# A change to a kernel

A Trainium2 kernel in raw Bass. Each change is traced through the code before it is run; then its result is given, and at the end why.

## The inputs

From the reference program:

~~~python
D_MODEL = 1024
BATCH = 1
SEQ = 512
DEPTH = 2
CHUNK = 64
Q_BLOCK = 128
EPS = 1e-6
GDN_WIDTH = D_MODEL // 2
GDN_HEAD_DIM = 128
GDN_HEADS = GDN_WIDTH // GDN_HEAD_DIM
CONV_K = 4
FOX_WIDTH = D_MODEL - GDN_WIDTH
FOX_HEAD_DIM = 64
FOX_HEADS = FOX_WIDTH // FOX_HEAD_DIM
MEM_TOKENS = 256
MEM_HEADS = 4
MEM_HEAD_DIM = D_MODEL // MEM_HEADS
PEER_HEADS = 8
PEER_KEYS = 128
PEER_EXPERTS = PEER_KEYS * PEER_KEYS
PEER_QDIM = 256
PEER_HALF = PEER_QDIM // 2
PEER_TOPK = 16
PEER_TOKEN_BLOCK = 128
IN_COLS = 3 * GDN_WIDTH + GDN_WIDTH + 2 * GDN_HEADS + 3 * FOX_WIDTH + FOX_HEADS
kernel_name = "hybrid_gdn_fox_peer_trunk"
_drawn_inputs = setup_inputs
def setup_inputs(seed: int = 0) -> dict:
    key = jax.random.key(seed)
    ks = jax.random.split(key, 26)
    nrm = jax.random.normal
    D = D_MODEL
    def gain(k, n):
        return 1.0 + 0.02 * nrm(k, (DEPTH, n), jnp.float32)
    dt = jnp.exp(jax.random.uniform(ks[5], (DEPTH, GDN_HEADS), jnp.float32,
                                    minval=np.log(1e-3), maxval=np.log(1e-1)))
    return {
        "x": nrm(ks[0], (BATCH, SEQ, D), jnp.float32),
        "mem": nrm(ks[1], (BATCH, MEM_TOKENS, D), jnp.float32),
        "mix_norm": gain(ks[2], D),
        "w_in": nrm(ks[3], (DEPTH, D, IN_COLS), jnp.float32) * D ** -0.5,
        "conv_w": nrm(ks[4], (DEPTH, CONV_K, 1, 3 * GDN_WIDTH), jnp.float32) * CONV_K ** -0.5,
        "a_log": jnp.log(jax.random.uniform(ks[6], (DEPTH, GDN_HEADS), jnp.float32, minval=1.0, maxval=16.0)),
        "dt_bias": dt + jnp.log(-jnp.expm1(-dt)),
        "gdn_out_norm": gain(ks[7], GDN_HEAD_DIM),
        "fox_q_norm": gain(ks[8], FOX_HEAD_DIM),
        "fox_k_norm": gain(ks[9], FOX_HEAD_DIM),
        "fox_f_bias": 2.0 + 0.5 * nrm(ks[10], (DEPTH, FOX_HEADS), jnp.float32),
        "w_out": nrm(ks[11], (DEPTH, D, D), jnp.float32) * D ** -0.5,
        "xattn_norm": gain(ks[12], D),
        "mem_norm": gain(ks[13], D),
        "w_mq": nrm(ks[14], (DEPTH, D, D), jnp.float32) * D ** -0.5,
        "w_mkv": nrm(ks[15], (DEPTH, D, 2 * D), jnp.float32) * D ** -0.5,
        "mq_norm": gain(ks[16], MEM_HEAD_DIM),
        "mk_norm": gain(ks[17], MEM_HEAD_DIM),
        "w_mo": nrm(ks[18], (DEPTH, D, D), jnp.float32) * D ** -0.5,
        "ffn_norm": gain(ks[19], D),
        "w_pq": nrm(ks[20], (DEPTH, D, PEER_HEADS * PEER_QDIM), jnp.float32) * D ** -0.5,
        "sub_keys": nrm(ks[21], (DEPTH, 2, PEER_HEADS, PEER_KEYS, PEER_HALF), jnp.float32) * PEER_HALF ** -0.5,
        "expert_u": nrm(ks[22], (DEPTH, PEER_EXPERTS, D), jnp.float32) * D ** -0.5,
        "expert_v": nrm(ks[23], (DEPTH, PEER_EXPERTS, D), jnp.float32) * PEER_HEADS ** -0.5,
    }
def setup_inputs(seed=0):
    import zlib
    import numpy as np
    out = dict(_drawn_inputs(seed))
    spreads = {}
    factors = {'xattn_norm': 3.627, 'mem_norm': 3.042, 'mq_norm': 3.55, 'mk_norm': 3.547}
    for name, (base, spread) in spreads.items():
        noise = np.random.default_rng([zlib.crc32(name.encode()), seed]).standard_normal(out[name].shape)
        drawn = base * np.exp(spread * noise) if base else spread * noise
        out[name] = __import__('jax').numpy.asarray(drawn.astype(out[name].dtype))
    for name, factor in factors.items():
        out[name] = (out[name] * factor).astype(out[name].dtype)
    return out
~~~

## The kernel

This version passes the check below. Parts that the changes do not touch are left out, as marked.

~~~python
import concourse.bass as bass
import numpy as np
from concourse import mybir
from contextlib import ExitStack
P = 128
D = 1024
SEQ = 512
DEPTH = 2
NT = SEQ // P
DC = D // P
CH = 64
GH = 4
# ... lines 13 to 17 left out
PH = 8
TOPK = 16
CONV_K = 4
NEXP_HI = 128
EPS = 1e-6
N_PAIRS = 11
PAIR_VS, PAIR_OUT, PAIR_MQ, PAIR_MK, PAIR_MV, PAIR_MO, PAIR_PQ = 3, 4, 5, 6, 7, 8, 9
WCHUNKS = 4
NEG = -1e30
# ... lines 27 to 34 stand in the diff
PC = {}
_at = 0
for _name, _n in (("mix", DC), ("xattn", DC), ("mem", DC), ("ffn", DC), ("conv", 12 * CONV_K), ("gdn_out", 1),
                  ("fox_q", 1), ("fox_k", 1), ("mq", 2), ("mk", 2), ("dt", GH), ("a_log", GH), ("f_bias", FH)):
    PC[_name] = _at
    _at += _n
# ... lines 41 to 43 left out
CC = {}
_at = 0
for _name, _n in (("ident", P), ("ones", P), ("tri_chunk", P), ("tri", P), ("strict", P),
                  ("level", LEVELS * P), ("causal", P), ("iota", P), ("row", 2 * NROW - 1), ("row2", 2 * NROW - 2), ("bias", 6)):
# ... lines 48 to 50 left out
def constants():
# ... lines 52 to 57 left out
    put("ident", np.eye(P))
# ... lines 59 to 65 left out
    put("iota", np.broadcast_to(b, (P, P)))
# ... lines 67 to 69 left out
    put("bias", np.broadcast_to(np.array([EPS, 0.0, 0.0, 0.0, 0.0, 0.0]), (P, 6)))
    put_rows = c[0:NROW, CC["bias"]:]
    put_rows[:, 1] = [1.0] * 8 + [1.0 / FD] * 16
    put_rows[:, 2] = [np.log(P ** -0.5)] * 4 + [0.0] * 4 + [np.log(FD ** -0.5)] * 8 + [0.0] * 8
    return c
def trunk_kernel(nc, x, mem, weights, params, consts, keys, expert_u, expert_v, out):
# ... lines 76 to 82 stand in the diff
    with ctx:
        def sb(name, shape, dt=f32):
            return ctx.enter_context(nc.sbuf_tensor(name, shape, dt))
        def sem(name):
            return ctx.enter_context(nc.semaphore(name))
        X = sb("X", [P, NT, D])
# ... lines 89 to 93 left out
        sb("arena", [P, ARENA])
        par = sb("par", [P, NPAR])
        cst = sb("cst", [P, NCONST])
        stats = sb("stats", [P, 256])
        PS = ctx.enter_context(nc.psum_tensor("PS", [P, 8, 512], f32))
        ident = cst[:, CC["ident"]:CC["ident"] + P]
# ... lines 100 to 104 left out
        iota = cst[:, CC["iota"]:CC["iota"] + P]
# ... lines 106 to 118 left out
        def area(name, offset, *dims, dt=f32):
            n = int(np.prod(dims))
            assert offset + n <= ARENA, (name, offset, dims)
            return nc.alloc_sbuf_tensor_at(name, [P, *dims], dt, offset=base + 4 * offset)[:]
        def area_r(name, offset, *dims):
            return area(name, offset, *dims, dt=f32r)
        def along(v, n):
            a = v.shape[1]
            return v.rearrange("p (a o) -> p a o", o=1).to_broadcast([P, a, n])
# ... lines 128 to 174 left out
        nmax = sb("nmax", [P, 32])
        rsum = sb("rsum", [P, 32])
        rinv = sb("rinv", [P, 32])
        crow_all = area("crow_all", 2 * 1024, FH, SEQ)
        fq_hi, fq_lo, fk_hi = (area_r(name, 24 * RW + i * 4 * SEQ, 4, SEQ) for i, name in enumerate(("fq_hi", "fq_lo", "fk_hi")))
        fk_lo = area_r("fk_lo", 24 * RW + 12 * SEQ + NT * 512, 4, SEQ)
        memx = area("memx", 0, MT, D)
        memT = area("memT", 2048, DC, MEM)
        mem_hi, mem_lo = area_r("mem_hi", 16384, DC, MEM), area_r("mem_lo", 2048, DC, MEM)
        qx = area("qx", 4096, DC, SEQ)
        kx = area("kx", 8192, DC, MEM)
        vx = area("vx", 10240, MT, D)
        xtmp = area("xtmp", 12288, 8, 512)
        h_hi, h_lo = area_r("h_hi", 0, DC, SEQ), area_r("h_lo", 4096, DC, SEQ)
# ... lines 189 to 191 left out
        hot_own = area("hot", 8192, 2, 2, HOT * P)
        def hot(t, s):
            return hot_own[:, s] if s < 2 else scores[:, t, (s - 2) * 2 * HOT * P:(s - 1) * 2 * HOT * P].rearrange("p (k n) -> p k n", k=2)
        u_raw = area("u_raw", 10240, 2, DC * P)
        u_hi, u_lo = area_r("u_hi", 12288, 2, DC * P), area_r("u_lo", 14336, 2, DC * P)
        act_ring = area("act_ring", 16384, 2, SEQ)
        picked = area("picked", 17408, 3, P)
        digitf = area("digitf", 17792, 2, P)
        digits = area("digits", 18048, 2, P, dt=u32)
        gstage = area("gstage", 26624, NEXP_HI, P)
        rest = area("rest", 43008, 4, P)
# ... lines 203 to 220 stand in the diff
        w_free = [sem("w_free0"), sem("w_free1")]
        layer_left, cleared, layer_entered = sem("layer_left"), sem("cleared"), sem("layer_entered")
        local = []
        def lsem(name):
            s = sem(name)
            local.append(s)
            return s
        stage_done = lsem("stage_done")
        rstd_ready, hn_ready, transposed, gained = lsem("rstd_ready"), lsem("hn_ready"), lsem("transposed"), lsem("gained")
        pad_zeroed, proj_done, raw_stored, conv_done = lsem("pad_zeroed"), lsem("proj_done"), lsem("raw_stored"), lsem("conv_done")
        softarg, softexp, gate_cols = lsem("softarg"), lsem("softexp"), lsem("gate_cols")
        sq_ready, ss_done, rs_ready, normed = lsem("sq_ready"), lsem("ss_done"), lsem("rs_ready"), lsem("normed")
        cums_done, cums_stored, cols_ready = lsem("cums_done"), lsem("cums_stored"), lsem("cols_ready")
        gb_done, gb_stored = lsem("gb_done"), lsem("gb_stored")
        kq_done, kq_used, diff_ready, decay_ready, mask_ready = (lsem("kq_done"), lsem("kq_used"), lsem("diff_ready"),
                                                                 lsem("decay_ready"), lsem("mask_ready"))
        eg_ready, qd_ready = lsem("eg_ready"), lsem("qd_ready")
        lev_ready, p_done, p_stored = lsem("lev_ready"), lsem("p_done"), lsem("p_stored")
        inv_done, inv_stored = lsem("inv_done"), lsem("inv_stored")
        uw_done = lsem("uw_done")
        ws_done, vnew_ready = lsem("ws_done"), lsem("vnew_ready")
        chunk_done, state_ready, o_stored = lsem("chunk_done"), lsem("state_ready"), lsem("o_stored")
        att_done, max_ready, exp_ready, prob_ready = lsem("att_done"), lsem("max_ready"), lsem("exp_ready"), lsem("prob_ready")
        pt_done, pt_stored, pv_done, o_ready = lsem("pt_done"), lsem("pt_stored"), lsem("pv_done"), lsem("o_ready")
        ot_done, ot_stored = lsem("ot_done"), lsem("ot_stored")
        crow_saved, crow_loaded = lsem("crow_saved"), lsem("crow_loaded")
        fqk_hi_ready = lsem("fqk_hi_ready")
        gemm_done = lsem("gemm_done")
        xg_done, xg_stored = lsem("xg_done"), lsem("xg_stored")
        sc_done, sc_stored = lsem("sc_done"), lsem("sc_stored")
        gate_diff, gate_exp, picks_ready, pickT_done, pickT_stored = (lsem("gate_diff"), lsem("gate_exp"), lsem("picks_ready"),
                                                                      lsem("pickT_done"), lsem("pickT_stored"))
        x_hi_ready, x_lo_ready = lsem("x_hi_ready"), lsem("x_lo_ready")
# ... lines 254 to 259 stand in the diff
        v_loaded = [lsem(f"v_loaded{r}") for r in range(QUAD)]
        gate_loaded = [lsem("gate_loaded0"), lsem("gate_loaded1")]
        saved_loaded = [lsem("saved_loaded0"), lsem("saved_loaded1")]
        uhi_ready, ulo_ready, vhi_ready, vlo_ready = lsem("uhi_ready"), lsem("ulo_ready"), lsem("vhi_ready"), lsem("vlo_ready")
        act_done, gelu_done, wt_ready, whi_ready, wlo_ready = (lsem("act_done"), lsem("gelu_done"), lsem("wt_ready"),
                                                               lsem("whi_ready"), lsem("wlo_ready"))
        tile_used, y_done = lsem("tile_used"), lsem("y_done")
# ... lines 267 to 279 left out
        def _(sp):
            sp.dma_start(X[:], x.rearrange("(t p) d -> p t d", p=P)).then_inc(x_loaded, 16)
            with nc.sync.Fori(0, DEPTH) as l:
                w_layer = weights[bass.ds(l, 1)].rearrange("l q s p n -> (l q) s p n")
                with nc.sync.Fori(0, N_PAIRS) as q:
                    for s in range(2):
                        sp.wait_ge(w_free[s], l * N_PAIRS + q + 1)
                        sp.dma_start(wring[:, s].rearrange("p c n -> p (c n)"),
                                     w_layer[bass.ds(q, 1), s].rearrange("q p n -> (q p) n")).then_inc(w_loaded[s], 16)
                u_layer = expert_u[bass.ds(l, 1)].rearrange("l i p n -> (l i) p n")
                v_layer = expert_v[bass.ds(l, 1)].rearrange("l (i p) n -> p (l i) n", p=P)
                def load_u(n, slot):
                    sp.wait_ge(uhi_ready, n + 1)
                    sp.wait_ge(ulo_ready, n + 1)
                    sp.dma_start(u_raw[:, slot], u_layer[bass.ds(n, 1)].rearrange("i p n -> (i p) n")).then_inc(u_loaded[slot], 16)
                sp.wait_ge(stage_done, 4 * (S_NORM3 + 1))
                with nc.sync.Fori(0, NEXP_HI // 2) as j:
                    for slot in range(2):
                        load_u(j * 2 + slot, slot)
# ... lines 299 to 310 stand in the diff
                for r in range(QUAD):
                    load_v(r, r)
                sp.wait_ge(stage_done, 4 * (S_PICK + 1))
                for slot in range(2):
                    sp.wait_ge(act_saved[slot], 16 * NEXP_HI // 2)
                def load_pair(g, ks):
                    for k in ks:
                        half, r = k // QUAD, k % QUAD
                        if r == 0:
                            sp.wait_ge(wt_ready, g * PAIR + (k + 4))
                            load_gated(g * 2 + half, half)
                        sp.wait_ge(vhi_ready, g * PAIR + (k + 1))
                        sp.wait_ge(vlo_ready, g * PAIR + (k + 1))
                        load_v(g * PAIR + k, r)
                load_pair(0, range(QUAD, PAIR))
                with nc.sync.Fori(1, NEXP_HI // PAIR) as g:
                    load_pair(g, range(PAIR))
                sp.wait_ge(stage_done, 4 * (S_PEER + 1))
                layer_end(sp, l)
            sp.dma_start(out.rearrange("(t p) d -> p t d", p=P), X[:]).then_inc(out_stored, 16)
            sp.wait_ge(out_stored, 16)
        @block.tensor
        def _(pe):
            mm = nc.tensor.matmul
# ... lines 335 to 378 left out
            def row_sums(base, lhsTs, squares):
                for i, lhsT in enumerate(lhsTs):
                    pe.wait_ge(sq_ready, base + i + 1)
                    mm(PS[0:NROW, 0, :], lhsT, squares[:, (base + i) % 2, :], start=i == 0, stop=i == len(lhsTs) - 1).then_inc(ss_done, 1)
# ... lines 383 to 393 left out
            with nc.tensor.Fori(0, DEPTH) as l:
                pe.sem_inc(act_done, 2)
                pe.sem_inc(spread_done, 4)
                pe.sem_inc(w_used, WCHUNKS)
                pe.sem_inc(tile_used, QUAD)
# ... lines 399 to 428 left out
                for h in range(GH):
# ... lines 430 to 432 left out
                    mm(PS[:, bank, :], sel(h, GH), row_T[0:GH, :], start=True, stop=True).then_inc(gb_done, 1)
# ... lines 434 to 586 left out
                for i in range(MH):
                    pe.wait_ge(normed, 20 + i + 1)
                    mm(PS[:, 2 + i % 4, 0:MEM], sel(i, NROW), xtmp[0:NROW, 5, 0:MEM], start=True, stop=True).then_inc(bc_done, 1)
# ... lines 590 to 634 left out
                for t in range(NT):
                    if t >= 2:
                        pe.wait_ge(sc_stored, t - 1)
                    for k in range(16):
                        last = mm(PS[:, 4 * (t % 2) + k // 4, (k % 4) * P:(k % 4 + 1) * P], qp[:, k, t * P:(t + 1) * P], keys_sb[:, k, :],
# ... lines 640 to 642 left out
                def expert_acts(n, slot):
                    pe.wait_ge(uhi_ready, n + 3)
                    pe.wait_ge(ulo_ready, n + 3)
                    pe.wait_ge(gelu_done, n + 1)
                    for c in range(DC):
                        cs = slice(c * P, (c + 1) * P)
                        last = parts_product(PS[:, slot, :], u_hi[:, slot, cs], u_lo[:, slot, cs], h_hi[:, c, :], h_lo[:, c, :],
# ... lines 650 to 668 stand in the diff
                                pe.wait_ge(hot_ready, step + 1)
# ... lines 670 to 676 stand in the diff
                    r = k % QUAD
                    pe.wait_ge(vhi_ready, g * PAIR + (k + 1 + QUAD))
# ... lines 679 to 685 stand in the diff
                        if final:
                            last.then_inc(y_done, 1)
                    if not final:
                        last.then_inc(tile_used, 1)
                n_pairs = NEXP_HI // PAIR
                for k in range(PAIR):
                    expert_values(0, k, k == 0, False)
                with nc.tensor.Fori(1, n_pairs - 1) as g:
                    for k in range(PAIR):
                        expert_values(g, k, False, False)
                for k in range(PAIR):
                    expert_values(n_pairs - 1, k, False, k == PAIR - 1)
# ... lines 698 to 700 left out
        def _(act):
# ... lines 702 to 706 left out
            def rstd(base, tiles):
                cols = slice(base, base + tiles)
                fn(rstd_col[:, cols], ss_col[:, cols], ACT.Ln, bias=eps_col, scale=1.0 / D)
                act.drain()
                fn(rstd_col[:, cols], rstd_col[:, cols], ACT.Exp, bias=zero_col, scale=-0.5).then_inc(rstd_ready, tiles)
# ... lines 712 to 733 left out
            with nc.scalar.Fori(0, DEPTH) as l:
                act.dma_start(par[:], params[bass.ds(l, 1)].rearrange("l p n -> (l p) n")).then_inc(par_loaded, 16)
# ... lines 736 to 739 left out
                act.sem_inc(vhi_ready, QUAD)
# ... lines 741 to 745 left out
                with nc.scalar.Fori(0, PAIR_VS) as q:
                    for s in range(2):
                        split_w(l, q, s, LATE)
                        split_w(l, q + s, 1 - s, EARLY)
                        for m in range(4):
                            b = s * 4 + m
                            act.wait_ge(proj_done, q * 8 + (b + 1))
                            fn(raw[:, bass.ds(q * 8 + b, 1), 3:RW].rearrange("p o n -> p (o n)"), PS[:, b, :], ACT.Copy).then_inc(raw_stored, 1)
# ... lines 754 to 799 left out
                for h in range(GH):
                    if h >= 2:
                        act.wait_ge(qd_ready, h - 1)
                    fn(tmp[:, 6 + h % 2, :], gb[:, h, :], ACT.Exp).then_inc(eg_ready, 1)
# ... lines 804 to 928 left out
                def gelu_saved(n, half_n, slot, first=False):
                    if not first:
                        act.wait_ge(act_saved[slot], half_n * 16)
                    gelu(n, slot)
                    act.wait_ge(gelu_done, n + 3)
                    act.dma_start(acts_dram[bass.ds(n, 1)].rearrange("i p n -> (i p) n"), act_ring[:, slot]).then_inc(act_saved[slot], 16)
                def acts_step(j, slot, first=False, final=False):
                    if not final:
                        split_u(j * 2 + (slot + 2), j + 1, slot)
                    gelu_saved(j * 2 + slot, j, slot, first)
                def gates_store(t, i):
                    n = NEXP_HI // GATE_CHUNKS
                    act.dma_start(gates_dram[t, :, bass.ds(i * n, n), :].rearrange("j i t -> j (i t)"),
                                  gstage[:, bass.ds(i * n, n), :].rearrange("j i t -> j (i t)")).then_inc(gates_out, 16)
                split_u(0, 0, 0)
                split_u(1, 0, 1)
                for t in range(NT):
# ... lines 946 to 966 stand in the diff
                    fn(pickT[:, 0:3, :].rearrange("p k n -> p (k n)"), PS[:, 4, 0:3 * P], ACT.Copy).then_inc(pickT_stored, 1)
                    acts_step(pairs - 1 + j0, 1)
                    if t:
                        act.wait_ge(gates_out, 16 * GATE_CHUNKS * t)
                    def spread_pair(j, final=False):
                        for slot in range(2):
                            acts_step(j + (j0 + pairs), slot, final=final)
                            for m in range(HOTS_PER_U):
                                ring = slot * HOTS_PER_U + m
                                step = j * (2 * HOTS_PER_U) + ring
# ... lines 977 to 983 stand in the diff
                        spread_pair(U_SPREAD // 2 - 1, final=True)
                    act.wait_ge(spread_stored, 2 + (t + 1) * HOTS)
                stage_end(act, l, S_PICK)
                with nc.scalar.Fori(0, NEXP_HI // PAIR) as g:
                    def split_v(k):
                        act.wait_ge(v_loaded[k % QUAD], g * 32 + 16 * (k // QUAD) + 16)
                        act.wait_ge(tile_used, g * PAIR + (k + 1))
                        fn(v_hi[:, k % QUAD, :], v_raw[:, k % QUAD, :], ACT.Copy).then_inc(vhi_ready, 1)
                    def split_gated(k):
                        act.wait_ge(wt_ready, g * PAIR + (k + 9))
                        act.wait_ge(tile_used, g * PAIR + (k + 1))
                        fn(g_hi[:, k % QUAD, :], wt_ring[:, k % 2, :], ACT.Copy).then_inc(whi_ready, 1)
                    for k in range(PAIR):
# ... lines 997 to 1001 left out
        def _(dve):
            v = nc.vector
            def norm(base, src, tiles, gain, dst):
                def evacuate(t):
                    k = base + t
                    dve.wait_ge(transposed, k + 1)
                    for half in range(2):
                        last = v.tensor_tensor(dst[:, 4 * half:4 * half + 4, t * P:(t + 1) * P], heads(2 * (k % 2) + half),
                                               along(par[:, PC[gain] + 4 * half:PC[gain] + 4 * half + 4], P), ALU.mult)
                    last.then_inc(gained, 1)
                for t in range(tiles):
# ... lines 1013 to 1016 left out
                    v.tensor_scalar(hn[:, k % 2, :], src[:, t, :], rstd_col[:, k:k + 1], None, ALU.mult).then_inc(hn_ready, 1)
# ... lines 1018 to 1020 left out
            def add_residual(base):
                for s in range(2):
                    for t in range(NT):
                        dve.wait_ge(gemm_done, base + s * NT + t + 1)
                        xs = X[:, t, s * 512:(s + 1) * 512]
                        v.tensor_tensor(xs, PS[:, s * NT + t, :], xs, ALU.add)
            def norm_items(base, items, apply, buf, between=None):
                for i, item in enumerate(items):
                    if i >= 2:
                        dve.wait_ge(ss_done, base + i - 1)
                    v.tensor_tensor(buf[:, (base + i) % 2, :], item, item, ALU.mult).then_inc(sq_ready, 1)
                if between is not None:
                    between()
                for i in range(len(items)):
                    dve.wait_ge(bc_done, base + i + 1)
                    apply(i, PS[:, 2 + i % 4, :])
            def split_x(x0, dst, src, hi, step=1):
                for i in range(DC // step):
                    cs = slice(i * step, (i + 1) * step)
# ... lines 1040 to 1045 stand in the diff
                dve.sem_inc(wt_ready, PAIR)
                dve.sem_inc(vlo_ready, QUAD)
                dve.sem_inc(wlo_ready, 2)
                norm(0, X, NT, "mix", hT)
                stage_end(dve, l, S_NORM1)
                split_x(XP_MIX, x_lo, hT, x_hi)
                dve.wait_ge(pad_zeroed, 1)
                with v.Fori(0, 12) as m:
                    dve.wait_ge(raw_stored, m + 9)
                    row = raw[:, bass.ds(m, 1), :].rearrange("p o n -> p (o n)")
                    dst = conv[:, bass.ds(m, 1), :].rearrange("p o n -> p (o n)")
                    def tap(j):
                        return par[:, bass.ds(m * CONV_K + PC["conv"] + j, 1)]
                    v.tensor_scalar(dst, row[:, 0:SEQ], tap(0), None, ALU.mult)
                    for j in range(1, CONV_K):
                        dve.drain()
                        last = v.scalar_tensor_tensor(dst, row[:, j:j + SEQ], tap(j), dst, ALU.mult, ALU.add)
# ... lines 1063 to 1066 left out
                v.tensor_tensor(small[:, :, 0:4], small[:, :, 0:4], dtb, ALU.add)
                v.tensor_tensor(small[:, :, 8:16], small[:, :, 8:16], fbb, ALU.add)
                dve.drain()
                v.tensor_scalar(small[:, :, 8:16], small[:, :, 8:16], -1.0, None, ALU.mult)
                dve.drain()
                v.scalar_tensor_tensor(soft[:, :, 0:4], small[:, :, 0:4], -1.0, small[:, :, 0:4], ALU.mult, ALU.max)
                v.scalar_tensor_tensor(soft[:, :, 8:16], small[:, :, 8:16], -1.0, small[:, :, 8:16], ALU.mult, ALU.max)
# ... lines 1074 to 1090 left out
                def apply_qk(i, rs):
                    x_i = qk_items[i]
                    if i < 8:
                        v.tensor_tensor(x_i, x_i, rs, ALU.mult).then_inc(normed, 1)
                    else:
                        v.scalar_tensor_tensor(x_i, x_i, pcol("fox_q" if i < 12 else "fox_k"), rs, ALU.mult, ALU.mult).then_inc(normed, 1)
# ... lines 1097 to 1147 left out
                for n in range(SEQ // CH):
# ... lines 1149 to 1151 left out
                    v.tensor_tensor(v_new[rows, n % 2, :], u_tok[rows, t, :], PS[rows, n % 2, :], ALU.subtract).then_inc(vnew_ready, 1)
# ... lines 1153 to 1161 left out
                def apply_o(i, rs):
                    v.scalar_tensor_tensor(yT[:, i, :], o_T[:, i, :], pcol("gdn_out"), rs, ALU.mult, ALU.mult)
                    dve.drain()
                    v.tensor_tensor(yT[:, i, :], yT[:, i, :], raw[:, 12 + i, 3:RW], ALU.mult).then_inc(normed, 1)
# ... lines 1166 to 1172 left out
                def fox_close(t):
# ... lines 1174 to 1178 left out
                    v.tensor_tensor(tmp[:, 4 + t % 2, :].rearrange("p (h n) -> p h n", n=FD),
                                    PS[:, 4 + t % 2, :].rearrange("p (h n) -> p h n", n=FD),
                                    along(rinv[:, t * FH:(t + 1) * FH], FD), ALU.mult).then_inc(o_ready, 1)
                dve.wait_ge(crow_loaded, 16)
                for i in range(NT * FH):
# ... lines 1184 to 1194 left out
                    v.tensor_reduce(nmax[:, i:i + 1], s_i[:, 0:n], AX.X, ALU.max, negate=True).then_inc(max_ready, 1)
# ... lines 1196 to 1209 left out
                def x_square(i):
# ... lines 1211 to 1215 left out
                    v.tensor_tensor(xtmp[:, 2 * (k % 2):2 * (k % 2) + 2, 0:n], src, src, ALU.mult).then_inc(sq_ready, 1)
# ... lines 1217 to 1227 left out
                def mem_normalise(i):
# ... lines 1229 to 1232 left out
                    v.tensor_scalar(p_i, p_i, rinv[:, i:i + 1], None, ALU.mult).then_inc(prob_ready, 1)
                for i in range(NT * MH):
# ... lines 1235 to 1237 left out
                    v.tensor_scalar(nmax[:, i:i + 1], nmax[:, i:i + 1], (2 * P) ** -0.5, None, ALU.mult).then_inc(max_ready, 1)
# ... lines 1239 to 1245 left out
                norm(2 * NT + MT, X, NT, "ffn", hT)
# ... lines 1247 to 1258 left out
                for t in range(NT):
# ... lines 1260 to 1263 left out
                    for h in range(PH):
                        v.tensor_tensor(cand.rearrange("p (a b) -> p a b", b=TOPK), along(top[:, 2 * h, :], TOPK),
                                        over(top[:, 2 * h + 1, :], TOPK), ALU.add)
                        dve.drain()
                        top16(cand, cand2, best[:, h, :], besti[:, h, :])
                    dve.drain()
# ... lines 1270 to 1277 stand in the diff
                    v.tensor_copy(digitf[:], digits[:])
                    dve.drain()
                    for side in range(2):
                        side_hot = scores[:, t, :].rearrange("p (k a) -> p k a", a=TOPK)
                        v.tensor_tensor(side_hot, along(digitf[:, side, :], TOPK), over(iota[:, 0:TOPK], P), ALU.is_equal)
                        dve.drain()
                        for h in range(PH):
                            v.tensor_tensor(side_hot[:, h * TOPK:(h + 1) * TOPK, :], side_hot[:, h * TOPK:(h + 1) * TOPK, :],
                                            over(topf[:, 2 * h + side, :], TOPK), ALU.mult)
                        dve.drain()
                        v.tensor_reduce(picked[:, side, :], side_hot, AX.X, ALU.add)
                        dve.drain()
                    dve.wait_ge(gate_exp, t + 1)
                    gate = picked[:, 2, :].rearrange("p (h k) -> p h k", k=TOPK)
                    v.tensor_reduce(rsum[:, 0:PH], gate, AX.X, ALU.add)
# ... lines 1293 to 1304 stand in the diff
                                v.tensor_scalar(hot(t, k)[:, 0, es], iota, hi_key, gate_col, ALU.is_equal, ALU.mult)
# ... lines 1306 to 1311 stand in the diff
                        if r == 0:
                            dve.wait_ge(gate_loaded[half], g * 16 + 16)
# ... lines 1314 to 1324 stand in the diff
                        v.tensor_tensor(g_lo[:, k % QUAD, :], wt_ring[:, k % 2, :], g_hi[:, k % QUAD, :].bitcast(f32), ALU.subtract).then_inc(wlo_ready, 1)
# ... lines 1326 to 1340 stand in the diff
        def _(pool):
            g = nc.gpsimd
            pool.wait_ge(const_loaded, 16)
            def split_w(q, s, cols=512):
                for c in range(DC):
                    pool.wait_ge(w_hi_ready, q * (2 * DC) + (s * DC + c + 1))
                    g.tensor_tensor(w_lo[:, c % WCHUNKS, 0:cols], wring[:, s, c, 0:cols], w_hi[:, c % WCHUNKS, 0:cols].bitcast(f32),
                                    ALU.subtract).then_inc(w_lo_ready, 1)
# ... lines 1349 to 1351 left out
            with g.Fori(0, DEPTH) as l:
# ... lines 1353 to 1355 left out
                with g.Fori(0, PAIR_VS) as q:
# ... lines 1357 to 1363 left out
                for t in range(NT):
# ... lines 1365 to 1367 left out
                    g.tensor_tensor(grid(5), over(strict, GH), along(beta[:, cols], P), ALU.mult)
# ... lines 1369 to 1375 left out
                for h in range(GH):
                    pool.wait_ge(eg_ready, h + 1)
                    g.tensor_tensor(qd[:, h, :], conv[:, h, :], tmp[:, 6 + h % 2, :], ALU.mult).then_inc(qd_ready, 1)
                stage_end(pool, l, S_KQ)
                for k in range(4 * LEVELS):
# ... lines 1381 to 1386 left out
                    g.tensor_tensor(tmp[:, k % 2, :].rearrange("p (h n) -> p h n", n=P),
                                    A[:, t, :].rearrange("p (h n) -> p h n", n=P), over(level(k // 4), GH), ALU.mult).then_inc(lev_ready, 1)
# ... lines 1389 to 1392 left out
                for k, pairs in ((S_OUT1, [PAIR_OUT]), (S_NORM2, []), (S_XPROJ, [PAIR_MQ, PAIR_MK, PAIR_MV]), (S_XNORM, []), (S_XATT, []),
                                 (S_OUT2, [PAIR_MO]), (S_NORM3, [])):
                    for q in pairs:
# ... lines 1396 to 1398 left out
                pool.dma_start(keys_sb.rearrange("p k n -> p (k n)"), keys[bass.ds(l, 1)].rearrange("l p n -> (l p) n")).then_inc(keys_loaded, 16)
# ... lines 1400 to 1402 left out
                def split_u(n, slot):
                    pool.wait_ge(uhi_ready, n + 3)
                    g.tensor_tensor(u_lo[:, slot, :], u_raw[:, slot, :], u_hi[:, slot, :].bitcast(f32), ALU.subtract).then_inc(ulo_ready, 1)
                for slot in range(2):
                    split_u(slot, slot)
                stage_end(pool, l, S_PQ)
                with g.Fori(1, NEXP_HI // 2) as j:
# ... lines 1410 to 1415 stand in the diff
                for s in local:
                    pool.sem_clear(s)
                pool.sem_inc(cleared, 1)
def kernel(**inputs):
    import numpy as _np
# ... lines 1421 to 1428 left out
    for l in range(DEPTH):
        w = a["w_in"][l]
        small = _np.zeros((D, 512), w.dtype)
# ... lines 1432 to 1460 left out
~~~

## The check

Each version is built for the chip and then run in the instruction-level simulator with its race detector on. The run must end, and the outputs must be finite and agree with the reference within bounds. A version can fail by a data race, a semaphore race, a deadlock, NaN or inf, wrong values, a read of memory that it has not written, or a refusal by the build. The simulator fills memory that was never written with NaN and refuses most reads of bytes that still belong to an earlier tile.

## Change 1, to the kernel above

~~~diff
--- before.py
+++ after.py
@@ -27,8 +27,12 @@
 HOT = 4
 HOTS = P // HOT
 GATE_CHUNKS = 4
-U_PER_T = NEXP_HI // NT
 U_SPREAD = 16
+U_PICK = 20
+U_FIRST = NEXP_HI - (NT - 1) * (U_PICK + U_SPREAD)
+NG = NT - 1
+GATHERS = 4
+N_SLOTS = P
 HOTS_PER_U = HOTS // U_SPREAD
 QUAD = 4
 PAIR = 2 * QUAD
@@ -76,7 +80,7 @@
     f32, u32 = mybir.dt.float32, mybir.dt.uint32
     ALU, ACT, AX = mybir.AluOpType, mybir.ActivationFunctionType, mybir.AxisListType
     f32r = mybir.dt.float32r
-    gates_dram = nc.dram_tensor("gates_dram", (NT - 1, P, NEXP_HI, P), f32, kind="Internal").ap()
+    gates_dram = nc.dram_tensor("gates_dram", (NG - 1, P, NEXP_HI, P), f32, kind="Internal").ap()
     crow_dram = nc.dram_tensor("crow_dram", (FH, SEQ), f32, kind="Internal").ap()
     acts_dram = nc.dram_tensor("acts_dram", (NEXP_HI, P, SEQ), f32, kind="Internal").ap()
     ctx = ExitStack()
@@ -203,18 +207,26 @@
         cand = area("cand", 43520, 2 * P)
         cand2 = area("cand2", 43776, 2 * P)
         v_hi, v_lo = area_r("v_hi", 0, QUAD, D), area_r("v_lo", 4096, QUAD, D)
-        g_hi, g_lo = area_r("g_hi", 8192, QUAD, SEQ), area_r("g_lo", 10240, QUAD, SEQ)
-        wt_ring = area("wt_ring", 12288, 2, SEQ)
+        g_hi, g_lo = area_r("g_hi", 8192, QUAD, NG * P), area_r("g_lo", 9728, QUAD, NG * P)
+        wt_ring = area("wt_ring", 11264, 2, NG * P)
         v_raw = area("v_raw", 18432, QUAD, D)
-        saved_ring = [area("saved0", 22528, QUAD, SEQ), area("saved1", 13312, QUAD, SEQ)]
-        gate_ring = [area("gates0", 43008, NT - 1, QUAD * P), area("gates1", 15360, NT - 1, QUAD * P)]
+        saved_ring = [area("saved0", 22528, QUAD, NG * P), area("saved1", 12032, QUAD, NG * P)]
+        gate_ring = [area("gates0", 43008, NG - 1, QUAD * P), area("gates1", 13568, NG - 1, QUAD * P)]
+        v_rows = [area(f"v_row{r}", at, D) for r, at in enumerate((14592, 15616, 16640, 24576))]
+        act0 = area("act0", 24064, N_SLOTS)
+        w0 = area("w0", 24192, N_SLOTS)
         top = sb("top", [P, 16, TOPK])
         topi = sb("topi", [P, 16, TOPK], u32)
         topf = sb("topf", [P, 16, TOPK])
         best = sb("best", [P, PH, TOPK])
         besti = sb("besti", [P, PH, TOPK], u32)
         pickT = sb("pickT", [P, 3, P])
-        print("REMAIN", nc.sbuf_bytes_remaining)
+        gate0 = sb("gate0", [P, N_SLOTS])
+        row_index = sb("row_index", [P, N_SLOTS], u32)
+        places = sb("places", [P, 2])
+        own_place, layer_rows = places[:, 0:1], places[:, 1:2]
+        act_index = area("act_index", 24320, N_SLOTS, dt=u32)
+        place_f = area("place_f", 24448, N_SLOTS)
         x_loaded, const_loaded, out_stored = sem("x_loaded"), sem("const_loaded"), sem("out_stored")
         par_loaded, mem_loaded, keys_loaded = sem("par_loaded"), sem("mem_loaded"), sem("keys_loaded")
         w_loaded = [sem("w_loaded0"), sem("w_loaded1")]
@@ -254,6 +266,9 @@
         w_hi_ready, w_lo_ready, w_used = lsem("w_hi_ready"), lsem("w_lo_ready"), lsem("w_used")
         hot_ready, spread_done, spread_stored = lsem("hot_ready"), lsem("spread_done"), lsem("spread_stored")
         bc_done = lsem("bc_done")
+        index_ready, macs_done = lsem("index_ready"), lsem("macs_done")
+        act_gathered = [lsem("act_gathered0"), lsem("act_gathered1")]
+        row_gathered = [lsem(f"row_gathered{r}") for r in range(GATHERS)]
         gates_out = lsem("gates_out")
         act_saved = [lsem("act_saved0"), lsem("act_saved1")]
         u_loaded = [lsem("u_loaded0"), lsem("u_loaded1")]
@@ -299,12 +314,12 @@
                 gates_by_row = gates_dram.rearrange("t p i c -> p t (i c)")
                 def load_gated(quad, half):
                     sp.dma_start(gate_ring[half], gates_by_row[:, :, bass.ds(quad * (QUAD * P), QUAD * P)]).then_inc(gate_loaded[half], 16)
-                    sp.dma_start(saved_ring[half], acts_dram[bass.ds(quad * QUAD, QUAD)].rearrange("i p n -> p i n")).then_inc(saved_loaded[half], 16)
+                    sp.dma_start(saved_ring[half], acts_dram[bass.ds(quad * QUAD, QUAD), :, P:SEQ].rearrange("i p n -> p i n")).then_inc(saved_loaded[half], 16)
                 def load_v(n, r):
                     sp.dma_start(v_raw[:, r], v_layer[:, bass.ds(n, 1), :].rearrange("p o n -> p (o n)")).then_inc(v_loaded[r], 16)
                 sp.wait_ge(picks_ready, NT)
-                sp.wait_ge(spread_done, 4 + (NT - 1) * HOTS)
-                sp.wait_ge(gates_out, 16 * GATE_CHUNKS * (NT - 1))
+                sp.wait_ge(spread_done, 4 + (NG - 1) * HOTS)
+                sp.wait_ge(gates_out, 16 * GATE_CHUNKS * (NG - 1))
                 for slot in range(2):
                     sp.wait_ge(act_saved[slot], 16 * QUAD // 2)
                 load_gated(0, 0)
@@ -650,19 +665,23 @@
                                              c == 0, c == DC - 1)
                     last.then_inc(act_done, 1)
                 pe.wait_ge(sc_stored, NT - 1)
-                for t in range(NT):
-                    with nc.tensor.Fori(0, (U_PER_T - U_SPREAD) // 2 - 1) as j:
+                with nc.tensor.Fori(0, U_FIRST // 2) as j:
+                    for slot in range(2):
+                        expert_acts(j * 2 + slot, slot)
+                for t in range(NG):
+                    u0 = U_FIRST + t * (U_PICK + U_SPREAD)
+                    with nc.tensor.Fori(0, U_PICK // 2 - 1) as j:
                         for slot in range(2):
-                            expert_acts(j * 2 + (t * U_PER_T + slot), slot)
-                    expert_acts((t + 1) * U_PER_T - U_SPREAD - 2, 0)
+                            expert_acts(j * 2 + (u0 + slot), slot)
+                    expert_acts(u0 + U_PICK - 2, 0)
                     pe.wait_ge(picks_ready, t + 1)
                     for k in range(3):
                         last = nc.tensor.transpose(PS[:, 4, k * P:(k + 1) * P], picked[:, k, :], ident)
                     last.then_inc(pickT_done, 1)
-                    expert_acts((t + 1) * U_PER_T - U_SPREAD - 1, 1)
+                    expert_acts(u0 + U_PICK - 1, 1)
                     with nc.tensor.Fori(0, U_SPREAD // 2) as j:
                         for slot in range(2):
-                            expert_acts(j * 2 + ((t + 1) * U_PER_T - U_SPREAD + slot), slot)
+                            expert_acts(j * 2 + (u0 + U_PICK + slot), slot)
                             for m in range(HOTS_PER_U):
                                 ring = slot * HOTS_PER_U + m
                                 step = j * (2 * HOTS_PER_U) + (t * HOTS + ring)
@@ -670,7 +689,7 @@
                                 pe.wait_ge(spread_stored, step + 1)
                                 for e in range(HOT):
                                     es = slice(e * P, (e + 1) * P)
-                                    last = mm(PS[:, 5 + ring % 2, es], hot(t, ring % 4)[:, 1, es], hot(t, ring % 4)[:, 0, es], start=True, stop=True)
+                                    last = mm(PS[:, 5 + ring % 2, es], hot(t + 1, ring % 4)[:, 1, es], hot(t + 1, ring % 4)[:, 0, es], start=True, stop=True)
                                 last.then_inc(spread_done, 1)
                 stage_end(pe, l, S_PICK)
                 def expert_values(g, k, first, final):
@@ -679,7 +698,7 @@
                     pe.wait_ge(whi_ready, g * PAIR + (k + 1))
                     pe.wait_ge(vlo_ready, g * PAIR + (k + 1 + QUAD))
                     pe.wait_ge(wlo_ready, g * PAIR + (k + 3))
-                    for i in range(2 * NT):
+                    for i in range(2 * NG):
                         t, half = i // 2, i % 2
                         ts, hs = slice(t * P, (t + 1) * P), slice(half * 512, (half + 1) * 512)
                         last = parts_product(PS[:, i, :], g_hi[:, r, ts], g_lo[:, r, ts], v_hi[:, r, hs], v_lo[:, r, hs], first, final)
@@ -946,21 +965,27 @@
                     act.wait_ge(sc_done, t + 1)
                     fn(scores[:, t, :], PS[:, 4 * (t % 2):4 * (t % 2) + 4, :].rearrange("p b n -> p (b n)"), ACT.Copy).then_inc(sc_stored, 1)
                 stage_end(act, l, S_PQ)
-                for t in range(NT):
-                    j0 = t * U_PER_T // 2
-                    pairs = (U_PER_T - U_SPREAD) // 2
-                    if t == 0:
-                        for slot in range(2):
-                            acts_step(0, slot, first=True)
-                    else:
+                for slot in range(2):
+                    acts_step(0, slot, first=True)
+                with nc.scalar.Fori(1, U_FIRST // 2 - 1) as j:
+                    for slot in range(2):
+                        acts_step(j, slot)
+                act.wait_ge(gate_diff, 1)
+                fn(picked[:, 2, :], picked[:, 2, :], ACT.Exp).then_inc(gate_exp, 1)
+                for slot in range(2):
+                    acts_step(U_FIRST // 2 - 1, slot)
+                for t in range(NG):
+                    j0 = (U_FIRST + t * (U_PICK + U_SPREAD)) // 2
+                    pairs = U_PICK // 2
+                    if t:
                         with nc.scalar.Fori(0, GATE_CHUNKS) as j:
                             gates_store(t - 1, j)
                             for slot in range(2):
                                 acts_step(j + j0, slot)
-                    with nc.scalar.Fori(GATE_CHUNKS if t else 1, pairs - 1) as j:
+                    with nc.scalar.Fori(GATE_CHUNKS if t else 0, pairs - 1) as j:
                         for slot in range(2):
                             acts_step(j + j0, slot)
-                    act.wait_ge(gate_diff, t + 1)
+                    act.wait_ge(gate_diff, t + 2)
                     fn(picked[:, 2, :], picked[:, 2, :], ACT.Exp).then_inc(gate_exp, 1)
                     acts_step(pairs - 1 + j0, 0)
                     act.wait_ge(pickT_done, t + 1)
@@ -977,7 +1002,7 @@
                                 act.wait_ge(spread_done, step + (t * HOTS + 5))
                                 fn(gstage[:, :, bass.ds(step * HOT, HOT)],
                                    PS[:, 5 + ring % 2, :].rearrange("p (e i) -> p i e", i=P), ACT.Copy).then_inc(spread_stored, 1)
-                    last_pair = t == NT - 1
+                    last_pair = t == NG - 1
                     with nc.scalar.Fori(0, U_SPREAD // 2 - last_pair) as j:
                         spread_pair(j)
                     if last_pair:
@@ -1040,6 +1065,11 @@
                     dve.wait_ge(x_hi_ready, x0 + i + 1)
                     v.tensor_tensor(dst[:, cs, :], src[:, cs, :], hi[:, cs, :].bitcast(f32), ALU.subtract).then_inc(x_lo_ready, 1)
             dve.wait_ge(const_loaded, 16)
+            v.tensor_tensor(gate0[:], ident, iota, ALU.mult)
+            v.memset(layer_rows, 0.0)
+            dve.drain()
+            v.tensor_reduce(own_place, gate0[:], AX.X, ALU.add)
+            dve.drain()
             dve.wait_ge(x_loaded, 16)
             with nc.vector.Fori(0, DEPTH) as l:
                 dve.wait_ge(par_loaded, l * 16 + 16)
@@ -1270,8 +1300,8 @@
                     flat = besti[:].rearrange("p h k -> p (h k)")
                     v.tensor_scalar(digits[:, 0, :], flat, 4, None, ALU.logical_shift_right)
                     v.tensor_scalar(digits[:, 1, :], flat, 15, None, ALU.bitwise_and)
-                    if t:
-                        dve.wait_ge(pickT_done, t)
+                    if t >= 2:
+                        dve.wait_ge(pickT_done, t - 1)
                     v.tensor_tensor(picked[:, 2, :].rearrange("p (h k) -> p h k", k=TOPK), best[:],
                                     best[:, :, 0:1].to_broadcast([P, PH, TOPK]), ALU.subtract)
                     dve.drain().then_inc(gate_diff, 1)
@@ -1293,12 +1323,19 @@
                     dve.drain()
                     v.reciprocal(rinv[:, 0:PH], rsum[:, 0:PH])
                     dve.drain()
+                    if t == 0:
+                        v.tensor_tensor(gate0.rearrange("p (h k) -> p h k", k=TOPK), gate, along(rinv[:, 0:PH], TOPK), ALU.mult)
+                        v.scalar_tensor_tensor(digitf[:, 0, :], picked[:, 0, :], float(P), picked[:, 1, :], ALU.mult, ALU.add)
+                        dve.drain()
+                        v.tensor_scalar(row_index[:], digitf[:, 0, :], layer_rows, None, ALU.add)
+                        dve.drain().then_inc(index_ready, 1)
+                        continue
                     v.tensor_tensor(gate, gate, along(rinv[:, 0:PH], TOPK), ALU.mult)
                     dve.drain().then_inc(picks_ready, 1)
-                    dve.wait_ge(pickT_stored, t + 1)
+                    dve.wait_ge(pickT_stored, t)
                     with v.Fori(0, HOTS // 4) as j:
                         for k in range(4):
-                            dve.wait_ge(spread_done, j * 4 + (t * HOTS + k + 1))
+                            dve.wait_ge(spread_done, j * 4 + ((t - 1) * HOTS + k + 1))
                             for e in range(HOT):
                                 es = slice(e * P, (e + 1) * P)
                                 hi_key, lo_key, gate_col = (pickT[:, r, bass.ds(j * (4 * HOT) + k * HOT + e, 1)] for r in range(3))
@@ -1306,6 +1343,12 @@
                                 last = v.tensor_scalar(hot(t, k)[:, 1, es], iota, lo_key, None, ALU.is_equal)
                             last.then_inc(hot_ready, 1)
                 stage_end(dve, l, S_PICK)
+                v.tensor_copy(place_f[:], row_index[:])
+                dve.drain()
+                v.tensor_scalar(place_f[:], place_f[:], layer_rows, float(SEQ), ALU.subtract, ALU.mult)
+                dve.drain()
+                v.tensor_scalar(act_index[:], place_f[:], own_place, None, ALU.add)
+                dve.drain().then_inc(index_ready, 1)
                 with v.Fori(0, NEXP_HI // PAIR) as g:
                     def gated_acts(k):
                         half, r = k // QUAD, k % QUAD
@@ -1314,11 +1357,11 @@
                             dve.wait_ge(saved_loaded[half], g * 16 + 16)
                         dve.wait_ge(wlo_ready, g * PAIR + (k + 1))
                         wt, saved = wt_ring[:, k % 2, :], saved_ring[half][:, r, :]
-                        last = (NT - 1) * P
+                        last = (NG - 1) * P
                         v.tensor_tensor(wt[:, 0:last].rearrange("p (t c) -> p t c", c=P),
                                         saved[:, 0:last].rearrange("p (t c) -> p t c", c=P),
                                         gate_ring[half][:, :, r * P:(r + 1) * P], ALU.mult)
-                        v.tensor_tensor(wt[:, last:SEQ], saved[:, last:SEQ],
+                        v.tensor_tensor(wt[:, last:NG * P], saved[:, last:NG * P],
                                         gstage[:, bass.ds(g * PAIR + k, 1), :].rearrange("p o c -> p (o c)"), ALU.mult).then_inc(wt_ready, 1)
                     def low_part(k):
                         dve.wait_ge(whi_ready, g * PAIR + (k + 1))
@@ -1326,15 +1369,29 @@
                     def low_values(k):
                         dve.wait_ge(vhi_ready, g * PAIR + (k + 1 + QUAD))
                         v.tensor_tensor(v_lo[:, k % QUAD, :], v_raw[:, k % QUAD, :], v_hi[:, k % QUAD, :].bitcast(f32), ALU.subtract).then_inc(vlo_ready, 1)
+                    def gathered_value(k):
+                        r = k % GATHERS
+                        dve.drain()
+                        dve.wait_ge(row_gathered[r], g * (16 * PAIR // GATHERS) + 16 * (k // GATHERS + 1))
+                        v.scalar_tensor_tensor(X[:, 0, :], v_rows[r][:], w0[:, bass.ds(g * PAIR + k, 1)], X[:, 0, :],
+                                               ALU.mult, ALU.add).then_inc(macs_done, 1)
+                    def gathered_weights(half):
+                        slots = bass.ds(g * PAIR + half * PAIR // 2, PAIR // 2)
+                        dve.wait_ge(act_gathered[half], g * (16 * PAIR // 2) + 16 * PAIR // 2)
+                        v.tensor_tensor(w0[:, slots], act0[:, slots], gate0[:, slots], ALU.mult)
                     for k in range(PAIR):
                         gated_acts(k)
                         low_values(k)
                         low_part(k)
-                for i in range(2 * NT):
-                    t, half = i // 2, i % 2
+                        if k % (PAIR // 2) == 0:
+                            gathered_weights(k // (PAIR // 2))
+                        gathered_value(k)
+                for i in range(2 * NG):
+                    t, half = i // 2 + 1, i % 2
                     dve.wait_ge(y_done, i + 1)
                     xs = X[:, t, half * 512:(half + 1) * 512]
                     v.tensor_tensor(xs, PS[:, i, :], xs, ALU.add)
+                v.tensor_scalar(layer_rows, layer_rows, float(NEXP_HI * P), None, ALU.add)
                 stage_end(dve, l, S_PEER)
                 layer_end(dve, l)
         @block.gpsimd
@@ -1410,6 +1467,25 @@
                     for slot in range(2):
                         split_u(j * 2 + slot, slot)
                 stage_end(pool, l, S_PICK)
+                def gather_acts(half_group):
+                    for k in range(half_group * (PAIR // 2), (half_group + 1) * (PAIR // 2)):
+                        g.indirect_dma_start(act0[:, k:k + 1], None, acts_by_place,
+                                             bass.IndirectOffsetOnAxis(act_index[:, k:k + 1], 0)).then_inc(act_gathered[half_group % 2], 16)
+                def gather_row(k):
+                    if k >= GATHERS:
+                        pool.wait_ge(macs_done, k - GATHERS + 1)
+                    g.indirect_dma_start(v_rows[k % GATHERS][:], None, value_rows,
+                                         bass.IndirectOffsetOnAxis(row_index[:, k:k + 1], 0)).then_inc(row_gathered[k % GATHERS], 16)
+                value_rows = expert_v.rearrange("l e d -> (l e) d")
+                acts_by_place = acts_dram.rearrange("i p (n o) -> (i p n) o", o=1)
+                for slot in range(2):
+                    pool.wait_ge(act_saved[slot], 16 * NEXP_HI // 2)
+                pool.wait_ge(index_ready, 2)
+                gather_acts(0)
+                for k in range(N_SLOTS):
+                    if k % (PAIR // 2) == 0 and k + PAIR // 2 < N_SLOTS:
+                        gather_acts(k // (PAIR // 2) + 1)
+                    gather_row(k)
                 stage_end(pool, l, S_PEER)
                 pool.wait_ge(layer_left, 4 * l + 4)
                 pool.sem_inc(layer_entered, 1)
~~~

### Trace

1. The diff, hunk by hunk.
 - Constants: U_PICK=20, U_FIRST=128-3*36=20, NG=3, GATHERS=4, N_SLOTS=128. U_PER_T goes.
 - gates_dram has 2 token planes in place of 3.
 - Arena: g_hi, g_lo, wt_ring, saved and gate rings shrink. v_rows, act0, w0, act_index and place_f are new. gate0, row_index and places are new SBUF tensors.
 - Semaphores: index_ready, macs_done, act_gathered[2], row_gathered[4], all local.
 - SP: the saved load takes columns P:SEQ. The spread_done and gates_out waits use NG-1.
 - PE: a first block of 20 experts, then NG rounds with hot(t+1). Values use 6 banks.
 - ACT: the matching act schedule, with the first gate Exp moved ahead of the loop.
 - DVE setup: own_place and layer_rows.
 - DVE picks: tile 0 takes a `continue`. The pickT_done, pickT_stored and spread_done waits shift by one.
 - DVE peer: an index conversion, gathered weights and MACs, and the residual over tiles 1..3.
 - Pool: indirect gathers after S_PICK.

2. Expert counts. PE runs Fori(0,10) twice over, giving 20. Each round gives 18+1+1+16=36, and three rounds give 108, total 128. ACT runs pair 0, pairs 1..8, then pair 9. Round t has j0=10+18t, with pairs j0..j0+8, j0+9, and 8 spread pairs. The last round has j0=46, so its spread covers pairs 56..63, and `final=True` lands on 63. Both sides visit 0..127 once in order.

3. Arena in words. g_hi 8192..9728, g_lo ..11264, wt_ring ..12032, saved1 ..13568, gates1 ..14592, v_rows 0..2 14592..17664, v_raw 18432..22528, saved0 22528..24064, act0 ..24192, w0 ..24320, act_index ..24448, place_f ..24576, v_row3 ..25600. gstage begins at 26624. gates0 is 43008..44032. No two peer-phase areas overlap. v_rows 1 and 2 lie over act_ring and picked, and Pool writes them only after its act_saved waits and `pool.wait_ge(index_ready, 2)`, an increment that follows DVE's stage_end of S_PICK. The fixed tensors grow by 512+512+8=1032 bytes. The rest of the total is left out, so no sum can be formed.

4. The SP hunk and its neighbours. Can each wait before load_gated(0, 0) be reached?
 - `sp.wait_ge(spread_done, 4 + (NG - 1) * HOTS)` is 4+2*32=68. PE seeds 4 and adds 32 per round for three rounds, reaching 100. Reached.
 - `sp.wait_ge(gates_out, 16 * GATE_CHUNKS * (NG - 1))` is 128. gates_store runs for t=1 and t=2, four chunks of 16 each, giving 128. Reached.
 - `sp.wait_ge(picks_ready, NT)` is not altered: the threshold is 4. The DVE producer needs a count.

5. DVE loop `for t in range(NT)`, run by hand.
 - t=0: digits, gate_diff to 1, Exp by ACT, reciprocal. Then `if t == 0:` writes gate0 and row_index, increments index_ready and executes `continue`. The line `dve.drain().then_inc(picks_ready, 1)` stands below it and is not emitted.
 - t=1: picks_ready becomes 1.
 - t=2: it becomes 2.
 - t=3: it becomes 3.
 The total for a layer is 3 against a wait for 4.

6. Could another increment of picks_ready make up the fourth? The semaphore comes from `lsem`, and every local one is cleared at layer end by `pool.sem_clear(s)`. The first layer starts with no earlier layer to borrow from. Some lines are left out, but they are the same in the passing version, where the DVE gave NT=4 and SP asked for exactly 4. PE asks `pe.wait_ge(picks_ready, t + 1)` before transposing picked. A hidden seed of one would let PE read picked before it was ready, so a seed contradicts the passing race check. The count stays 3, and SP stops in layer 0.

7. Who depends on SP? The loads after the stopped wait are load_gated(0, 0) and load_v(r, r). ACT's split_v waits `act.wait_ge(v_loaded[k % QUAD], ...)` for 16, and DVE's gated_acts waits `dve.wait_ge(gate_loaded[half], g * 16 + 16)`. Neither arrives. SP itself cannot be freed by a later stage, because no later picks_ready increment exists. This is a cycle with no exit.

8. Do the other engines get as far as that point without an earlier stop? ACT meets gate_diff 1, then t+2=2,3,4 for three rounds, and DVE supplies 4. DVE waits pickT_done t-1 = 1 and 2 for t=2,3, and pickT_stored 1..3, while PE and ACT supply 3. At t=1 no wait protects picked[:, 2], but its ACT reader was closed by `dve.wait_ge(gate_exp, t + 1)` at t=0, and tile 0 is not transposed. DVE's hot loop for t waits from (t-1)*32+1, with the seed of 4 leaving the ring distance intact. hot(t+1) in PE matches hot(t, k) in DVE. S_PICK is reached.

9. New arithmetic. own_place sums ident times iota, giving p. The largest place is 16383*512+127=8388607, below 2^24, and the Trainium skill's vector engine page gives exact integers up to there. row_index peaks at 32767. The index tiles are written and drained before index_ready reaches 2.

10. Pool gathers. act_gathered[0] gets 4*16=64 from group 0. At k=4 `gather_acts(k // (PAIR // 2) + 1)` issues group 2 on the same semaphore before gather_row(4) waits for macs_done. Can the wait for 64 be met by group 2's increments? The Trainium skill, DMA: Bandwidth & Descriptors, warns that two DMAs in flight on one semaphore let an early completion fill the count. That is a possible semaphore race. DVE's wait on it, however, comes after gated_acts(0), which is stuck on gate_loaded[0]. The wait is never executed, so this fault lies behind the first one.

11. Values: six banks 0..5 with g_hi width 384 agree with the residual `t = i // 2 + 1`. These lines are not reached.

12. Weighing. The certain fault on every schedule is picks_ready ending at 3 while SP waits for 4, in layer 0. The act_gathered sharing is second and stands behind the hang. An unseen space limit is the only thing that could come sooner. The expected result is a deadlock.

Verdict before the run: it deadlocks (chance of passing: 3 in 100).

### Result

The version deadlocked.

~~~text
DeadlockException: Deadlock detected!
simulate(): machine quiescent with 5 timeline(s) still parked — deadlock:
  Core 0: SP waits for DVE, DVE waits for SP.
  The program has branches, so an instruction said to be still to come may never run.
  Core 0: SP is stuck at I-193 (EventSemaphore, just before kernel.py:316): picks_ready (Sem172) is 3 and must be >= 4. DVE I-8912 (Drain, just after kernel.py:1333) adds 1 on each pass of its loop, and DVE is stuck in that loop at I-10459; 2 more instructions would add to it.
  Core 0: DVE is stuck at I-10459 (EventSemaphore, just before kernel.py:1361): gate_loaded0 (Sem201) is 0 and must be >= 16. SP I-195 (DMACopy, kernel.py:316) would add 16, but comes 2 instructions after I-193, where SP is stuck; 1 more instruction would add to it.
  Core 0: PE is stuck at I-4707 (EventSemaphore, just before kernel.py:361): vhi_ready (Sem207) is 4 and must be >= 5. ACT I-5298 (EventSemaphore, just before kernel.py:724) adds 4 on each pass of its loop, and ACT is stuck in that loop at I-12334; 8 more instructions would add to it.
  Core 0: PL is stuck at I-11252 (RegisterMove, just before kernel.py:1477): macs_done (Sem185) is 0 and must be >= 1. DVE I-10499 (TensorScalarPtr, kernel.py:1376) would add 1, but comes 13 instructions after I-10459, where DVE is stuck; 7 more instructions would add to it.
  ... the rest is left out
~~~

## Trying a fix

Steps 4 to 7 found it: SP at I-193 sees picks_ready at 3 against 4, and DVE at I-10459 holds gate_loaded0 at 0. SP must ask for NG. The act_gathered sharing of step 10 is mended too, by issuing gather_acts behind gather_row's macs_done wait.

~~~diff
--- before.py
+++ after.py
@@ -318,5 +318,5 @@
                 def load_v(n, r):
                     sp.dma_start(v_raw[:, r], v_layer[:, bass.ds(n, 1), :].rearrange("p o n -> p (o n)")).then_inc(v_loaded[r], 16)
-                sp.wait_ge(picks_ready, NT)
+                sp.wait_ge(picks_ready, NG)
                 sp.wait_ge(spread_done, 4 + (NG - 1) * HOTS)
                 sp.wait_ge(gates_out, 16 * GATE_CHUNKS * (NG - 1))
@@ -1484,7 +1484,7 @@
                 gather_acts(0)
                 for k in range(N_SLOTS):
+                    gather_row(k)
                     if k % (PAIR // 2) == 0 and k + PAIR // 2 < N_SLOTS:
                         gather_acts(k // (PAIR // 2) + 1)
-                    gather_row(k)
                 stage_end(pool, l, S_PEER)
                 pool.wait_ge(layer_left, 4 * l + 4)
~~~

The third picks_ready increment follows tile 3's last use of cand and scores as picks, so load_gated may start there. At k=4, gather_row waits for macs_done 1, which follows DVE's act_gathered[0] wait for 64; only then does group 2 start. Group 1 is issued at k=0, before value 4 needs it, so no new cycle forms. The gathers' arithmetic and the second layer, neither yet run to the end, are the remaining risk. Chance of passing: 83 in 100.

The patched version deadlocked.

~~~text
DeadlockException: Deadlock detected!
simulate(): machine quiescent with 5 timeline(s) still parked — deadlock:
  The program has branches, so an instruction said to be still to come may never run.
  Core 0: PL is stuck at I-11593 (DMACopy, kernel.py:1477): it waits for descriptor-ring space: Sem187 is 448 and must be >= 1472.
  Core 0: DVE is stuck at I-12456 (FusedRegOps, just before kernel.py:1376): row_gathered1 (Sem189) is 208 and must be >= 224. PL I-11231 (DMACopy, kernel.py:1477) adds 16 on each pass of its loop, and PL is stuck in that loop at I-11593; 31 more instructions would add to it.
  Core 0: SP is stuck at I-12243 (FusedRegOps, just before kernel.py:319): vlo_ready (Sem208) is 58 and must be >= 59. DVE I-7326 (EventSemaphore, just before kernel.py:1042) adds 4 on each pass of its loop, and DVE is stuck in that loop at I-12456; 8 more instructions would add to it.
[cut]
~~~

### A second try, on top of the first

The first fault is gone: SP passes picks_ready and the run goes on, so another fault that it hid now shows. Pool's gather_row DMA at line 1477 waits for ring space until Sem187 reaches 1472. By declaration order between macs_done (Sem185) and row_gathered1 (Sem189), Sem187 is act_gathered1. A layer adds 64 gathers of 16, or 1024; 1472 is 1024 + 448, so the ring likely counts across layers while `pool.sem_clear(s)` has emptied the semaphore between them. In layer 1 it holds 448, with groups 1 to 13 landed, and cannot reach 1472. DVE's row_gathered1 and SP's vlo_ready waits follow; the message is cut there. The change made these semaphores with lsem. All six must live across layers, as keys_loaded does, and DVE's waits must add the layer's count.

~~~diff
--- before.py
+++ after.py
@@ -268,6 +268,6 @@
         bc_done = lsem("bc_done")
         index_ready, macs_done = lsem("index_ready"), lsem("macs_done")
-        act_gathered = [lsem("act_gathered0"), lsem("act_gathered1")]
-        row_gathered = [lsem(f"row_gathered{r}") for r in range(GATHERS)]
+        act_gathered = [sem("act_gathered0"), sem("act_gathered1")]
+        row_gathered = [sem(f"row_gathered{r}") for r in range(GATHERS)]
         gates_out = lsem("gates_out")
         act_saved = [lsem("act_saved0"), lsem("act_saved1")]
@@ -1373,10 +1373,10 @@
                         r = k % GATHERS
                         dve.drain()
-                        dve.wait_ge(row_gathered[r], g * (16 * PAIR // GATHERS) + 16 * (k // GATHERS + 1))
+                        dve.wait_ge(row_gathered[r], l * (16 * N_SLOTS // GATHERS) + g * (16 * PAIR // GATHERS) + 16 * (k // GATHERS + 1))
                         v.scalar_tensor_tensor(X[:, 0, :], v_rows[r][:], w0[:, bass.ds(g * PAIR + k, 1)], X[:, 0, :],
                                                ALU.mult, ALU.add).then_inc(macs_done, 1)
                     def gathered_weights(half):
                         slots = bass.ds(g * PAIR + half * PAIR // 2, PAIR // 2)
-                        dve.wait_ge(act_gathered[half], g * (16 * PAIR // 2) + 16 * PAIR // 2)
+                        dve.wait_ge(act_gathered[half], l * (16 * N_SLOTS // 2) + g * (16 * PAIR // 2) + 16 * PAIR // 2)
                         v.tensor_tensor(w0[:, slots], act0[:, slots], gate0[:, slots], ALU.mult)
                     for k in range(PAIR):
~~~

Without the clear, act_gathered1 climbs from 1024 through 1472 to 2048, and each row semaphore from 512 to 1024, so the ring's counts can be met. DVE's added terms, 1024 and 512 per layer, match 64 and 32 gathers of 16. Layer 0's waits are unchanged, and its last increments come before the handover. Risks left are a limit on a semaphore's value, registers for the longer expressions, and the comparison of values, not yet reached. Chance of passing: 83 in 100.

The patched version passed the check.

The run confirms that both layers end with values within bounds; the patched version was not run on a chip. The patch cures both deadlocks. No run tested the reordering of `gather_acts` alone; it gives up issuing a group's gathers ahead of `gather_row`'s wait. "All six must live across layers" is shown for `act_gathered1` alone. Of groups 1 to 13, only the seven odd ones signal `act_gathered1`; their 28 gathers give the 448. That the ring counts across layers remains an inference, drawn from 1472 being above the 1024 that one layer adds. The first try's sentence on when `load_gated` may start rests partly on left-out lines, among them the place of `scores`; the passing run reported no race there.

## Why change 1 failed

A threshold above the total of all increments is never met: that rule follows from what a wait for at least a count means, and the code gives both counts. Before the change all four tiles reached the increment, which made `NT` right. A chip would hang as well, since the semaphore has no other printed producer. This was not run on a chip.

The second deadlock and the passing run fit a second rule. A count that runs on across layers cannot be met, once it is above what one layer adds, by a semaphore that is cleared between them. Before the change, the printed Pool DMA, the load of `keys_sb`, signalled `keys_loaded`, which is made with `sem` and is not in `local`.

The trace in hindsight. The trace's verdict was right. Step 5 decided it, with step 4 giving the threshold. One number is false: step 9 says "the largest place is 16383*512+127=8388607"; the product and sum give 8388223, still below 2^24. Step 6 argued around left-out lines that could seed `picks_ready`; the printed value 3 settles that doubt. Step 3 could form no space total; the build succeeded. Step 10's fault, group 2 sharing `act_gathered[0]` with group 0, was not reported by a run. The patched version does not have it: `gather_row(k)` precedes `gather_acts`, so at k = 4 the wait for `macs_done` comes first, and that MAC follows DVE's wait for group 0. Step 1 noted that the new semaphores are "all local", and step 6 named the clear, but no step asked what the clear does to the Pool gathers in the second layer.

To carry over. When a change makes one loop iteration `continue` past an increment, or shortens a count from `NT` to `NG`, list every wait on that semaphore in all engines and compare each threshold with the new total of increments. When it adds many Pool DMAs inside a layer loop, check also whether their semaphores are cleared between layers.
